# A change to a kernel

A Trainium2 kernel in raw Bass. Each change is traced through the code before it is run; then its result is given, and at the end why.

## The inputs

From the reference program:

~~~python
D_MODEL = 1024
BATCH = 1
SEQ = 512
DEPTH = 2
N_EVEN = (DEPTH + 1) // 2
N_ODD = DEPTH // 2
HGRN_HEADS = 4
HGRN_DK = 128
HGRN_DV = 128
HGRN_QK_WIDTH = HGRN_HEADS * HGRN_DK
HGRN_V_WIDTH = HGRN_HEADS * HGRN_DV
HGRN_CHUNK = 32
S5_WIDTH = D_MODEL // 2
S5_GROUP = 16
S5_GROUPS = S5_WIDTH // S5_GROUP
S5_STATE = 64
EVEN_PROJ = 2 * HGRN_QK_WIDTH + 2 * HGRN_V_WIDTH + S5_WIDTH
EVEN_MIX = HGRN_V_WIDTH + S5_WIDTH
GDN_HEADS = 8
GDN_DK = 128
GDN_DV = 128
GDN_QK = GDN_HEADS * GDN_DK
GDN_V = GDN_HEADS * GDN_DV
GDN_CONV = 4
GDN_CHUNK = 64
ODD_PROJ = 2 * GDN_QK + 2 * GDN_V + 2 * GDN_HEADS
PEER_HEADS = 8
PEER_NKEYS = 128
PEER_EXPERTS = PEER_NKEYS * PEER_NKEYS
PEER_DKEY = 256
PEER_DHALF = PEER_DKEY // 2
PEER_TOPK = 16
PEER_BLOCK = 128
RMS_EPS = 1e-6
L2_EPS = 1e-6
kernel_name = 'hybrid_hgrn2_s5_gdn_peer'
~~~

The reference program's inputs, by name, type and shape:

~~~text
x: float32 [1, 512, 1024]
norm_mix_w: float32 [2, 1024]
norm_ffn_w: float32 [2, 1024]
norm_out_w: float32 [1024]
ev_in_w: float32 [1, 1024, 2560]
ev_out_w: float32 [1, 1024, 1024]
hgrn_lb: float32 [2, 512]
hgrn_gn_w: float32 [1, 128]
s5_a_re: float32 [1, 32, 64]
s5_a_im: float32 [1, 32, 64]
s5_log_dt: float32 [1, 32]
s5_b_re: float32 [1, 32, 64, 16]
s5_b_im: float32 [1, 32, 64, 16]
s5_c_re: float32 [1, 32, 16, 64]
s5_c_im: float32 [1, 32, 16, 64]
s5_d: float32 [1, 32, 16]
s5_glu_w: float32 [1, 512, 512]
od_in_w: float32 [1, 1024, 4112]
od_out_w: float32 [1, 1024, 1024]
gdn_conv_w: float32 [1, 4, 3072]
gdn_a_log: float32 [1, 8]
gdn_dt_bias: float32 [1, 8]
gdn_gn_w: float32 [1, 128]
peer_wq: float32 [2, 1024, 2048]
peer_sub_keys: float32 [2, 2, 128, 128]
peer_u: float32 [2, 16384, 1024]
peer_v: float32 [2, 16384, 1024]
~~~

## The kernel

This version passes the check below. Parts that the changes do not touch are left out, as marked.

~~~python
import math
from contextlib import ExitStack
import concourse.bass as bass
from concourse import mybir
F32 = mybir.dt.float32
I32 = mybir.dt.int32
U32 = mybir.dt.uint32
ALU = mybir.AluOpType
ACT = mybir.ActivationFunctionType
AX = mybir.AxisListType
P = 128
D = 1024
T = 512
DC = D // P
TT = T // P
HG = 4
HC = 32
NCH = T // HC
ST = 16
GH = 8
PH = 8
NK = 128
TOPK = 16
E = NK * NK
EPS = 1e-6
HGRN_SCALE = 128 ** -0.5
GDN_SCALE = 128 ** -0.5
TWO_PI_HI = 6.28125
TWO_PI_LO = 6.283185307179586 - 6.28125
ROUND = 12582912.0
LOWEST = -3.0e38
ROOT_SET = "natural_log_exp_and_others"
NS = 8
NS_LONG = 15
PAIRS = 4
HEADS = PH * TT
GT = 2 * P
ROUNDS = 2 * HEADS
ROUTE_SLOT = 9
NSLOT = 4
SMALL = [("norm_w", 5 * DC), ("s5_are", ST), ("s5_aim", ST), ("s5_ldt", ST), ("s5_d", 4),
         ("lb", 8), ("gn", 2), ("conv", 96), ("ab", 16), ("ba_w", DC * 16), ("keys", 4 * NK)]
SMALL_AT = {}
_at = 0
for _n, _w in SMALL:
    SMALL_AT[_n] = (_at, _w)
    _at += _w
NSMALL = _at
ARENA = 42888
class Chain:
    def __init__(self, eng, sem):
        self.eng, self.sem, self.base, self.k = eng, sem, 0, 0
    def link(self, ins):
        self.k += 1
        ins.then_inc(self.sem, 1)
        self.eng.wait_ge(self.sem, self.base + self.k)
def query_at(gi, q):
    r = (-2, 14, 30, 46)[gi] + q
    return 16 * r + (8 if r == 0 else 9 if r % 8 == 0 and r > 0 else 2)
def head_in_at(g, hd):
    return 13 + 25 * hd if g else (-167, -152, -119, -107)[hd]
def head_at(g, hd):
    return head_in_at(1, hd) + 5 if g else (-139, -132, -112, -100)[hd]
def state_at(g, st):
    return 6 + 7 * st if g else 4 * st - 134
def proj_at(g, x):
    if x[0] != "u":
        return head_in_at(g, x[0]) + 3 * x[1]
    return 1 + 3 * x[1] if g else (-170, -155, -128, -123)[x[1]]
PROJ = [("u", i) for i in range(4)] + [(hd, j) for hd in range(HG) for j in range(4)]
PROJ_N = {(g, x): 20 * g + n for g in range(2) for n, x in enumerate(sorted(PROJ, key=lambda x: proj_at(g, x)))}
def mixed_at(g):
    return state_at(g, ST) + 2
def first_at(m):
    return 16 * (17, 33)[m]
def spread(part):
    raw, at, by = SPREAD[part]
    return lambda t: at + (t - raw) * by
SPREAD = {"even": (1, 8, 1.05), 0: (16 * 17, 16 * 17, 1.0), 1: (16 * 33, 16 * 33, 1.0)}
def back_at(m, p):
    return first_at(m) + 32 + 6 * m + 34 * p
def front_at(m, p):
    return back_at(m, p - 1) + 7 if p else first_at(m) + 11 + 6 * m
def z_at(m, c):
    if m == 0:
        return back_at(0, 3) + (14 + 1.5 * c if c < 3 else 35 + 1.5 * (c - 3))
    return first_at(1) + 11 + (1.5 * c if c < 4 else 9 + 2.5 * (c - 4))
def z_banks(m):
    return (0, 1, 2, 3) if m else (0, 1, 0, 1)
def gated(n):
    return n if n <= 4 else n + 4
def front_step(p):
    return 3 if p else 2.5
def out_at(gi):
    return (0, 126, z_at(0, DC) + 2, back_at(1, 3) + 34)[gi]
LONG_FROM = 46 * TOPK
def slot_of(at):
    return at % NS if at < LONG_FROM else (at - LONG_FROM) % NS_LONG
SLOT_BEFORE, SLOT_USE = {}, {}
_uses = {}
for _i in range(ROUNDS * TOPK):
    _held = _uses.setdefault(slot_of(_i), [])
    SLOT_BEFORE[_i] = _held[-1] if _held else None
    SLOT_USE[_i] = len(_held) + 1
    _held.append(_i)
def block_of(k):
    return 2 * (k // 8) + k % 2
def rows_at(t, i):
    return TOPK * PH * t + (-7, -5.5, -4, -2.5, 0.5, 2, 3.5, 5)[i]
def out_step(gi):
    return (0, 2.5, 1.5, 1.5)[gi]
def out_slot(gi):
    return spread(("even", 0, 1)[gi - 1])
def g_slot(g):
    return spread("even") if g else None
def weight_order():
    todo = []
    for g in range(2):
        for x in PROJ:
            at = x[1] if x[0] == "u" else (8, 4, 12, 16)[x[1]] + x[0]
            todo.append((spread("even")(proj_at(g, x)) if g else proj_at(g, x), 1, "e_mm", PROJ_N[g, x], at))
    for gi in range(4):
        for q in range(PH):
            for c in range(2):
                todo.append((query_at(gi, q) + 1.5 * c, 0, "q_mm", (PH * gi + q) * 2 + c,
                             (28, 84)[gi // 2] + 2 * q + c))
        if gi:
            for c in range(8):
                todo.append((out_slot(gi)(out_at(gi) + out_step(gi) * c), 1, "o_mm", 8 * (gi - 1) + c, (20, 76)[gi // 2] + c))
    for m in range(2):
        for p in range(4):
            for i in range(6):
                todo.append((spread(m)(front_at(m, p) + front_step(p) * i), 1, "m_mm", (4 * m + p) * 6 + i,
                             44 + 8 * (i // 2) + 2 * p + i % 2))
    todo.sort()
    return todo
WROUND = [int(x[0] // TOPK) for x in weight_order()]
WEIGHTS = [x[2:] for x in weight_order()]
WSLOT = {(x[0], x[1]): n for n, x in enumerate(WEIGHTS)}
def side_order():
    todo = [(-10, "q", 0, -1), (-9, "sc", 0, -1), (-8, "q", 0, -2), (-7, "sc", 0, -2), (4.5, "q", 0, 0), (6.7, "sc", 0, 0)]
    for gi in range(4):
        for q in range(PH):
            if gi or q > 1:
                todo += [(query_at(gi, q) + 1.5, "q", gi, q), (query_at(gi, q) + 4.5, "sc", gi, q)]
    for t in range(1, 2 * TT):
        todo += [(rows_at(t, i), "x", t, i) for i in range(8)]
    for t in range(2 * TT):
        todo += [(TOPK * (PH * t + 8) + (6, 7, 8.5)[i], "hy", t, i) for i in range(3)]
    todo.sort()
    return [x[1:] for x in todo]
SIDE = {x: n for n, x in enumerate(side_order())}
SIDE_MM = {}
# ... lines 154 to 157 left out
def states_before(n):
    return 2 * min(n, 4) + max(n - 4, 0)
class Paced:
    def __init__(self, start, steps, slot=None):
        self.start, self.steps, self.slot = start, steps, slot or (lambda t: t)
        self.due = self.slot(start)
    def upto(self, now):
        while self.due <= now:
            step = next(self.steps, None)
            self.due = math.inf if step is None else self.slot(self.start + step)
def trunk(nc, xT, wall, glu_w, s5_b, s5_bt, s5_c, small, uv_tab, out):
    ctx = ExitStack()
    with ctx:
        def sb(name, shape, dt=F32):
            return ctx.enter_context(nc.sbuf_tensor(name, shape, dt))
        def sem(name):
            return ctx.enter_context(nc.semaphore(name))
# ... lines 175 to 189 left out
        xps = [ctx.enter_context(nc.psum_tensor(f"xps{i}", [P, 2, T], F32)) for i in range(2)]
        ps = [xps[i // 2][:, i % 2, :] for i in range(4)]
        ps += [ctx.enter_context(nc.psum_tensor(f"ps{i}", [P, T], F32)) for i in range(4, 8)]
        def region(at, *shape):
            n = 1
            for x in shape:
                n *= x
            assert at + n <= ARENA, (at, n)
            v = arena[:, at:at + n]
            if len(shape) == 2:
                return v.rearrange("p (a b) -> p a b", a=shape[0])
            if len(shape) == 3:
                return v.rearrange("p (a b c) -> p a b c", a=shape[0], b=shape[1])
            return v
        def small_in(name):
            a, w = SMALL_AT[name]
            return consts[:, a:a + w]
# ... lines 207 to 238 left out
        def head_buf(g, hd, i, n=GT):
            at = (40200 if g else 2432 * hd) + GT * i
            return arena[:, at:at + n]
        def head_q(g, hd):
            return head_buf(g, hd, 0)
        def head_cum(g, hd):
            return head_buf(g, hd, 1)
        def head_att(g, hd):
            return head_buf(g, hd, 2)
        def head_key(g, hd):
            return head_buf(g, hd, 4)
        def head_ke(g, hd):
            return head_buf(g, hd, 5)
        def head_kd(g, hd):
            return head_buf(g, hd, 6)
        def head_v(g, hd):
            return head_buf(g, hd, 7)
        def head_gate(g, hd):
            return head_buf(g, hd, 3)
        def head_tok(g, hd):
            return head_buf(g, hd, 4, 2 * GT).rearrange("p (x t d) -> p x t d", x=2, t=2)
        def head_state(g, hd, c):
            return head_buf(g, hd, 6, 7 * P)[:, P * c - P:P * c] if c else hstate[:, hd, :]
        def head_banks(g, hd):
            return (ps[4], ps[5]) if g == 0 and hd % 2 else (ps[0], ps[1])
        def u_bank(g, i):
            return ps[i % 2 if g else 6][:, 0:GT]
        def drive_bank(g, st):
            return ps[2 if g or st % 2 == 0 else 7][:, 0:GT]
        def lane(g, st):
            at = 258 * (st % 2) + 37120 if g else 258 * (st % 8) + 15872
            return arena[:, at:at + 258].rearrange("p (w t) -> p w t", w=2)
        def by_pairs(q):
            return uT[:, q, :].rearrange("p (t e) -> p e t", e=2)
        sc = region(0, PH + 2, 2 * NK)
        xrep = region(2560, 4, D)
        ycur = region(6656, D)
# ... lines 276 to 281 left out
        def pair_row(at, part):
            n = slot_of(at)
            row = ring[:, n, :] if n < NS else ring_more[:, n - NS, :]
            return row[:, D * part:D * part + D]
        def whole_row(at):
            n = slot_of(at)
            return ring[:, n, :] if n < NS else ring_more[:, n - NS, :]
        hm = region(26112, DC, GT)
        raw = [region(28160 + 520 * i, 520) for i in range(3)]
        conv = [region(29720 + T * i, T) for i in range(3)]
        kbT, qdT, vb, invT, negA, inv, lmT, xs, kbe, ktail = (region(31256 + T * i, T) for i in range(10))
        zT = region(36376, GH, GT)
        gstate = region(38424, GH, P)
        maskl = region(39448, 2, 7, P)
        vnew = region(41240, 2, P)
        hsq = [[region(40200 + T * i, T) for i in range(4)], [region(26112 + T * i, T) for i in range(4)],
               [kbT, qdT, vb, negA]]
        mix = [[mixh[:, j, :] for j in range(HG)] + [uT[:, j, :] for j in range(4)], [zT[:, k, :] for k in range(DC)]]
        lowm = mask32
        wdiag = scr[:, 0, 0:GT].rearrange("p (b j c) -> p b j c", b=PAIRS, j=2)
        cand = scr[:, 1, GT:T]
        hot2 = scr[:, 2, 0:GT].rearrange("p (a b) -> p a b", a=TOPK)
        mine = scr[:, 2, 0:P].rearrange("p (x n j) -> p x n j", n=TOPK, j=2)
        hot = scr[:, 2, GT:T].rearrange("p (a b) -> p a b", a=TOPK)
        z_w = [region(28160 + D * c, DC, P) for c in range(DC)]
        z_gate = [region(41496 + T * i, T) for i in range(2)]
        tails = scr[:, 3, 0:72].rearrange("p (i a b) -> p i a b", i=3, b=3)
        trt, nrt = rt[:, 0:GT], rt[:, GT:T]
        swap, place = sel[:, 0:P], sel[:, P:P + 32]
        in_block = sel[:, P + 32:P + 36].rearrange("p (h j) -> p h j", h=2).unsqueeze(2).to_broadcast([P, 2, TOPK, 2])
        na = cols[:, 16:24]
        dec_c, beta_c, kbe_c, tail_c, tot_c, g_c, gt0, gt1 = (
            cols[:, 480 + 16 * i:496 + 16 * i].rearrange("p (t h) -> p t h", t=2) for i in range(8))
        def raw_in(i):
            return raw[i][:, 0:518].rearrange("p (e t) -> p e t", e=2)
        def heads2(x):
            return x.rearrange("p (e t) -> p e t", e=2)
        def tiles4(x):
            return x.rearrange("p (j x) -> p j x", j=4)
        def tl(j):
            return slice(P * j, P * j + P)
        def own_tokens(gi):
            return slice(GT * (gi % 2), GT * (gi % 2) + GT)
        def rcol(i, n, dt=F32):
            return cols[:, i:i + n].bitcast(dt) if dt is not F32 else cols[:, i:i + n]
        top_v = rcol(64, 32).rearrange("p (c k) -> p c k", c=2)
        top_i = rcol(96, 32, U32).rearrange("p (c k) -> p c k", c=2)
        top_f = rcol(128, 32).rearrange("p (c k) -> p c k", c=2)
        sel_v, sel_p = rcol(160, TOPK), rcol(176, TOPK, U32)
        sel_a, sel_b = rcol(192, TOPK, U32), rcol(208, TOPK, U32)
        pos_a, pos_b = rcol(224, TOPK), rcol(240, TOPK)
        exp_a, exp_b = rcol(256, TOPK), rcol(272, TOPK)
        soft_e, soft_m, soft_s = rcol(288, TOPK), rcol(304, 1), rcol(305, 1)
        ids = [rcol(320 + 16 * i, TOPK, U32) for i in range(2)]
        gate = [rcol(352 + 16 * i, TOPK) for i in range(2)]
        dots = [rcol(384 + 16 * i, TOPK) for i in range(2)]
        def score_at(t, q):
            return 2 + q if t % 2 else q % 2
        def in_blocks(x):
            return x.unsqueeze(1).unsqueeze(3).to_broadcast([P, 2, TOPK, 2])
        s = {n: sem(n) for n in (
            "z_loaded", "z_mm", "ba_mm", "beta_ready", "a_abs", "a_ln", "gcol_ready", "dec_mm", "cols_exp",
            "scale_cols", "tail_exp", "raw_ready", "conv_done", "l2_sq", "l2_sum", "l2_root", "l2_done", "v_ready",
            "z_done", "bc_mm", "kb_ready", "gq_exp", "qd_ready", "msk_mm", "lm_exp", "kk_mm", "negA_ready",
            "eye_ready", "ktr_mm", "kt_ready", "vtr_mm", "vb_ready", "qk_mm", "att_ready", "x_mm", "xs_copied",
            "y_mm", "wt_done", "wt_act", "kc_mm", "kc_ready", "vn_mm", "vn_ready", "gds_mm", "gs_ready", "go_done",
            "g_sq", "g_sum", "g_root", "mix1_ready", "out_added", "hsq_ready", "hsum", "h_root", "xn_ready",
            "first_w", "first_mm", "xn_first", "q_first", "rows_mm", "rows_done",
            "q_mm", "m_mm", "o_mm", "side_mm", "side_done", "na_ready",
            "ids_found", "ids_mm", "gate_found",
            "soft_in", "soft_exp", "ids_ready", "dot_done", "v_free", "w_ready",
            "y_copied", "tile_root",
            "tile_normed", "half_normed", "small_loaded", "bc_loaded", "glu_loaded", "out_stored",
            "const_pool", "masks_built", "sq_ready", "sum_ready", "root_ready", "hm_ready", "e_mm", "u_ready",
            "dve_own", "act_own", "pool_own", "s5_theta", "s5_trig_exp", "s5_ctab", "s5_bu", "s5_xy",
            "s5_pr", "s5_y", "ab_ready", "ab_tr", "baw_ready", "k0_mm", "k0_ready", "s5_ysum", "s5_gelu", "s5_glu", "s5_sig", "mixu_ready",
# ... lines 358 to 364 left out
        def s5t(i, w):
            return tab_t[:, i, 0:ST * w].rearrange("p (a b) -> p a b", a=ST)
# ... lines 367 to 370 left out
            def load(n):
                if n >= NSLOT:
                    before = WEIGHTS[n - NSLOT]
                    sp.wait_ge(s[before[0]], before[1] + 1)
                sp.dma_start(wring[:, n % NSLOT, :, :], wall[WEIGHTS[n][2]]).then_inc(w_arrived[n % NSLOT], 16)
# ... lines 376 to 391 left out
            def store(t):
                sp.wait_ge(s["tile_normed"], t - 1)
                sp.dma_start(out[:, :, P * (t - TT):P * (t - TT) + P], ysq).then_inc(s["out_stored"], 16)
            def load_z(chunks):
                for c in chunks:
                    sp.dma_start(z_w[c], wall[68 + c]).then_inc(s["z_loaded"], 16)
# ... lines 398 to 424 left out
        def _(pool):
# ... lines 426 to 442 left out
            def gather(g, k):
                at = g * TOPK + k
                if k == 0:
                    pool.wait_ge(s["ids_ready"], g + 1)
                    if g == 0:
                        pool.wait_ge(s["first_mm"], 4)
# ... lines 449 to 466 left out
        def _(pe):
            def norm_sum(g):
                for k in range(DC):
                    if k % 4 == 0:
                        pe.wait_ge(s["sq_ready"], 2 * g + k // 4 + 1)
                    mm = pe.matmul(ps[(2, 6)[g]][:, 0:GT], mean_d[:, :], (halves, halves1)[g][:, k, :], start=(k == 0),
                                   stop=(k == DC - 1))
                mm.then_inc(s["sum_ready"], 1)
            pe.wait_ge(s["const_pool"], 1)
            norm_sum(0)
            def second_norm():
                pe.wait_ge(s["u_ready"], 4)
                norm_sum(1)
                yield 0
            def weights(stream, count, half, o, rhs, first=True):
                n = WSLOT[stream, count]
                if half == 0:
                    pe.wait_ge(w_arrived[n % NSLOT], 16 * (n // NSLOT + 1))
                for k in range(4 * half, 4 * half + 4):
                    mm = pe.matmul(o, wring[:, n % NSLOT, k, :], rhs[k], start=(first and k == 0),
                                   stop=(k == DC - 1), skip_group_check=True)
                if half:
                    mm.then_inc(s[stream], 1)
            side = ps[7]
            def side_free(key):
                if SIDE[key]:
                    pe.wait_ge(s["side_done"], SIDE[key])
            def query(gi, q, c):
                if c == 0:
                    side_free(("q", gi, q))
                    pe.wait_ge(s["xn_ready"], gi + 1)
                for half in range(2):
                    weights("q_mm", (PH * gi + q) * 2 + c, half, side[:, GT * c:GT * c + GT],
                            [xn[:, k, :] for k in range(DC)])
            def scores(gi, q):
                side_free(("sc", gi, q))
                for j in range(4):
                    mm = pe.matmul(side[:, tl(j)], pq[:, j % 2, tl(j // 2)], keys[:, gi // 2, j % 2, :],
                                   start=(j == 0), stop=(j == 3), skip_group_check=True)
                mm.then_inc(s["side_mm"], 1)
            def first_tile_rows(i):
                pe.wait_ge(s["xn_first"], 1)
                if i >= 2:
                    pe.wait_ge(s["rows_done"], i - 1)
                for k in range(4):
                    for e in range(4):
                        mm = pe.matmul(ps[i % 2][32 * e:32 * e + 32, tl(k)], xn[:, 4 * (i % 2) + k, 32 * (i // 2):32 * (i // 2) + 32],
                                       ident[:, :], start=True, stop=True, skip_group_check=True)
                mm.then_inc(s["rows_mm"], 1)
            def to_rows(t, i):
                side_free(("x", t, i))
                pe.wait_ge(s["xn_ready"], t // 2 + 1)
                at = P * (t % 2) + 32 * (i // 2)
                for k in range(4):
                    for e in range(4):
                        mm = pe.matmul(side[32 * e:32 * e + 32, tl(k)], xn[:, 4 * (i % 2) + k, at:at + 32], ident[:, :],
                                       start=True, stop=True, skip_group_check=True)
                mm.then_inc(s["side_mm"], 1)
            def across(g):
                pe.wait_ge(s["ids_found"], g + 1)
                if g:
                    pe.wait_ge(s["ids_ready"], g)
                    pe.wait_ge(s["gate_found"], g)
                for e in range(4):
                    mm = pe.matmul(ps[6][32 * e:32 * e + 32, 0:2 * TOPK], place,
                                   mine[:, :, 4 * e:4 * e + 4, :].rearrange("p x n j -> p x (n j)"), start=True,
                                   stop=True, skip_group_check=True)
                mm.then_inc(s["ids_mm"], 1)
            def values(g, b):
                at = g * TOPK + 2 * b
                pe.wait_ge(s["w_ready"], 8 * g + b + 1)
                if b == 0 and g and g % PH == 0:
                    pe.wait_ge(s["y_copied"], g // PH)
                for half in range(2):
                    for j in range(2):
                        c = (block_of(2 * b + j) + 2 * half) % 4
                        mm = pe.matmul(ps[4 + half][32 * c:32 * c + 32, :], wdiag[:, b % PAIRS, j, :],
                                       pair_row(at + j, 1)[:, T * half:T * half + T],
                                       start=(g % PH == 0 and b % 4 == 0), stop=False, skip_group_check=True)
                        if half:
                            mm.then_inc(s["v_free"], 1)
            def finish(t, i):
                last = t == 2 * TT - 1
                def residual(i, o):
                    for k in range(4 * i, 4 * i + 4):
                        pe.matmul(o[:, tl(k % 4)], ident[:, :], h[:, k, tl(t % TT)], start=(k % 4 == 0), stop=False,
                                  skip_group_check=True)
                o = ps[0] if last and i == 1 else side
                if not (last and i == 1):
                    side_free(("hy", t, i))
# ... lines 557 to 569 left out
                mm.then_inc(s["side_mm"], 1)
            def proj(g, x, half, o):
                weights("e_mm", PROJ_N[g, x], half, o, [hm[:, k, :] for k in range(DC)])
            def u_rows(g):
# ... lines 574 to 603 left out
                def drive(st):
                    q, jj, n = st // 4, st % 4, ST * g + st
                    r = slice(32 * jj, 32 * jj + 32)
                    if jj == 0:
                        pe.wait_ge(s["u_ready"], 4 * g + q + 1)
                    pe.wait_ge(s["s5_xy"], n)
                    o = drive_bank(g, st)
                    for i in range(2):
                        for e, w in enumerate((baw, bw)):
                            mm = pe.matmul(o[:, tl(i)], w[r, i, q, :], by_pairs(q)[r, e, :], start=(e == 0),
                                           stop=(e == 1), skip_group_check=True)
                    mm.then_inc(s["s5_bu"], 1)
# ... lines 616 to 678 left out
            def head(g, hd):
# ... lines 680 to 717 left out
                pe.matmul(b1[:, 0:GT], mean_h[:, :], head_cum(g, hd), start=True, stop=True).then_inc(s["hg_sum"], 1)
            def first_rows(t, half, chunks):
                banks = ((ps[0], ps[1]), (ps[2], ps[4]))[t]
                for c in chunks:
                    if half == 0:
                        pe.wait_ge(s["first_w"], 16 * (4 if c < 4 else DC))
                    for k in range(4 * half, 4 * half + 4):
                        mm = pe.matmul(banks[c // 4][:, tl(c % 4)], first_w[c][:, k, :], mix[0][k][:, tl(t)],
                                       start=(c % 4 == 0 and k == 0), stop=(k == DC - 1), skip_group_check=True)
                    if half and c % 4 == 3:
                        mm.then_inc(s["first_mm"], 1)
            def first_sum(t):
                for k in range(DC):
                    if k % 4 == 0:
                        pe.wait_ge(s["hsq_ready"], 2 * t + k // 4 + 1)
                    mm = pe.matmul(ps[(3, 5)[t]][:, 0:P], mean_d[:, :], first_sq2[t][:, k, :], start=(k == 0),
                                   stop=(k == DC - 1))
                mm.then_inc(s["hsum"], 1)
            def first_query(hd):
                side_free(("q", 0, -1 - hd))
                pe.wait_ge(s["xn_first"], 1)
                for c in range(2):
                    n = WSLOT["q_mm", 2 * hd + c]
                    pe.wait_ge(w_arrived[n % NSLOT], 16 * (n // NSLOT + 1))
                    for k in range(DC):
                        mm = pe.matmul(side[:, GT * c:GT * c + P], wring[:, n % NSLOT, k, :], xn[:, k, tl(0)],
                                       start=(k == 0), stop=(k == DC - 1), skip_group_check=True)
                mm.then_inc(s["q_first"], 1)
            def first_scores(hd):
                side_free(("sc", 0, -1 - hd))
                for j in range(2):
                    mm = pe.matmul(side[:, tl(j)], pq[:, j, 0:P], keys[:, 0, j, :], start=(j == 0), stop=(j == 1),
                                   skip_group_check=True)
                mm.then_inc(s["side_mm"], 1)
            def two_heads():
                side_free(("q", 0, 0))
                pe.wait_ge(s["xn_ready"], 1)
                for hd in range(2):
                    for c in range(2):
# ... lines 757 to 759 left out
                        for k in range(DC):
                            mm = pe.matmul(side[:, at:at + P], wring[:, n % NSLOT, k, :], xn[:, k, tl(1)],
                                           start=(k == 0), stop=(k == DC - 1), skip_group_check=True)
                        mm.then_inc(s["q_mm"], 1)
                yield 3
                side_free(("sc", 0, 0))
# ... lines 766 to 770 left out
                def part(ks, n):
                    o = ps[(6, 5)[n // 2]][:, GT * (n % 2):GT * (n % 2) + GT]
                    for k in ks:
                        mm = pe.matmul(o, glu_w2[0][:, k, P * n:P * n + P], uT[:, k, :], start=(n % 2 + k == 0),
                                       stop=(k == 3), skip_group_check=True)
                    return mm
# ... lines 777 to 794 left out
            def glu(g):
                pe.wait_ge(s["s5_gelu"], 3)
                pe.wait_ge(s["glu_loaded"], 32)
                for n in range(4):
                    o = ps[2 + n // 2][:, GT * (n % 2):GT * (n % 2) + GT]
                    for k in range(4):
                        mm = pe.matmul(o, glu_w2[1][:, k, P * n:P * n + P], uT[:, k, :], start=(k == 0), stop=(k == 3),
                                       skip_group_check=True)
                    if n % 2:
                        mm.then_inc(s["s5_glu"], 1)
                        if n == 1:
                            yield 1
# ... lines 807 to 1048 left out
            first_sum(1)
            queries = {query_at(gi, q): (gi, q) for gi in range(4) for q in range(PH) if gi or q > 1}
            rows = {rows_at(t, i): (t, i) for t in range(1, 2 * TT) for i in range(8)}
            for r in range(ROUNDS + 1):
                done = r // PH - 1 if r % PH == 0 and r else None
                for x in range(2 * TOPK):
                    k = x / 2
# ... lines 1056 to 1074 left out
        def _(act):
            own = Chain(act, s["act_own"])
            def squares(g):
                act.wait_ge(x_loaded[g], 16)
                for i in range(2):
                    act.activation((halves, halves1)[g][:, 4 * i:4 * i + 4, :], h[:, 4 * i:4 * i + 4, own_tokens(g)],
                                   ACT.Square).then_inc(s["sq_ready"], 1)
            def norm_root(g):
                act.preload_act_table_set(ROOT_SET)
                act.wait_ge(s["sum_ready"], g + 1)
                root = (trt, nrt)[g]
                own.link(act.activation(root, ps[(2, 6)[g]][:, 0:GT], ACT.Ln, bias=eps_col))
                act.activation(root, root, ACT.Exp, scale=-0.5).then_inc(s["root_ready"], 1)
            def second_norm():
                act.wait_ge(s["mixh_ready"], 1)
                squares(1)
                yield 12
                norm_root(1)
            act.wait_ge(s["small_loaded"], 16)
            act.activation(cols[:, 16:32], small_in("s5_ldt"), ACT.Exp).then_inc(s["s5_trig_exp"], 1)
            act.wait_ge(s["const_pool"], 1)
            act.wait_ge(s["masks_built"], 1)
            squares(0)
            act.wait_ge(s["s5_theta"], 2)
            act.activation(cols[:, 32:48], cols[:, 32:48], ACT.Exp).then_inc(s["s5_trig_exp"], 1)
            act.activation(cols[:, 4:12], cols[:, 4:12], ACT.Exp).then_inc(s["s5_trig_exp"], 1)
            act.wait_ge(s["s5_theta"], 3)
            act.activation(cols[:, 416:432], cols[:, 416:432], ACT.Sin)
            act.activation(cols[:, 432:448], cols[:, 432:448], ACT.Sin).then_inc(s["s5_trig_exp"], 1)
            norm_root(0)
            side = ps[7]
            def mark(ins):
                own.k += 1
                ins.then_inc(own.sem, 1)
            def settled():
                act.wait_ge(own.sem, own.base + own.k)
            def query(gi, q):
                act.wait_ge(s["q_mm"], (PH * gi + q) * 2 + 2)
                act.activation(pq, side[:, :].rearrange("p (c t) -> p c t", c=2), ACT.Copy).then_inc(s["side_done"], 1)
            def scores(gi, q):
                act.wait_ge(s["side_mm"], SIDE_MM["sc", gi, q])
                if q > 1:
                    act.wait_ge(s["ids_ready"], 2 * PH * gi + q - 1)
                elif gi:
                    act.wait_ge(s["ids_ready"], 2 * PH * (gi - 1) + PH + q + 1)
                for t in range(2):
                    m = act.activation(sc[:, score_at(t, q), :], side[:, GT * t:GT * t + GT], ACT.Copy)
                m.then_inc(s["side_done"], 1)
            def first_tile_rows(i):
                act.wait_ge(s["rows_mm"], i + 1)
                act.activation(xrep[:, i // 2, T * (i % 2):T * (i % 2) + T], ps[i % 2][:, :],
                               ACT.Copy).then_inc(s["rows_done"], 1)
            def to_rows(t, i):
                act.wait_ge(s["side_mm"], SIDE_MM["x", t, i])
                act.wait_ge(s["dot_done"], PH * TOPK * t - TOPK + 8 * (i // 4) + 7 + i // 2 % 2)
                act.activation(xrep[:, i // 2, T * (i % 2):T * (i % 2) + T], side[:, :],
                               ACT.Copy).then_inc(s["side_done"], 1)
            def soft(g):
                act.wait_ge(s["soft_in"], g + 1)
                act.activation(soft_e, sel_v, ACT.Exp, bias=soft_m, accum_out=soft_s).then_inc(s["soft_exp"], 1)
            def gelus(g, b):
                two = range(2 * b, 2 * b + 2)
                act.wait_ge(s["dot_done"], g * TOPK + 2 * b + 2)
                if 8 * g + b >= PAIRS:
                    act.wait_ge(s["v_free"], 2 * (8 * g + b - PAIRS) + 2)
# ... lines 1140 to 1145 left out
                for n in two:
                    m = act.activation(wdiag[:, b % PAIRS, n % 2, :], wdiag[:, b % PAIRS, n % 2, :], ACT.Copy,
                                       scale=gate[g % 2][:, n:n + 1])
                m.then_inc(s["w_ready"], 1)
            def y_rows(t):
                act.wait_ge(s["v_free"], (t + 1) * PH * TOPK)
                if t > TT:
                    act.wait_ge(s["out_stored"], 16 * (t - TT))
                for i in range(2):
                    m = act.activation(ycur[:, T * i:T * i + T], ps[4 + i][:, :], ACT.Copy)
                m.then_inc(s["y_copied"], 1)
            def finish(t, i):
                act.wait_ge(s["side_mm"], SIDE_MM["hy", t, i])
                if i < 2:
                    src = (ps[0] if t == 2 * TT - 1 and i == 1 else side)[:, :].rearrange("p (k t) -> p k t", k=4)
                    act.activation(h[:, 4 * i:4 * i + 4, tl(t % TT)], src, ACT.Copy)
                    act.activation(ysq[:, 4 * i:4 * i + 4, :], src, ACT.Square).then_inc(s["side_done"], 1)
                else:
# ... lines 1164 to 1166 left out
                    root = trt[:, tl(t % 2)]
                    act.activation(root, side[:, 0:P], ACT.Ln, bias=eps_col).then_inc(s["side_done"], 1)
                    act.wait_ge(s["side_done"], SIDE["hy", t, i] + 1)
                    act.activation(root, root, ACT.Exp, scale=-0.5).then_inc(s["tile_root"], 1)
            def decay_rate():
                act.activation(na, small_in("ab")[:, 0:GH], ACT.Exp).then_inc(s["s5_trig_exp"], 1)
            def u_rows(g):
                for i in range(4):
                    yield proj_at(g, ("u", i)) - proj_at(g, ("u", 0)) + 3
                    act.wait_ge(s["e_mm"], PROJ_N[g, ("u", i)] + 1)
                    act.activation(uT[:, i, :], u_bank(g, i), ACT.Copy).then_inc(s["u_ready"], 1)
            def pair_weights():
                for i in range(2):
                    act.wait_ge(s["ab_tr"], i + 1)
                    act.activation(baw[:, i], ps[(2, 7)[i]][:, :].rearrange("p (q t) -> p q t", q=4),
                                   ACT.Copy).then_inc(s["baw_ready"], 1)
                yield 0
            def head_in(g, hd):
# ... lines 1185 to 1201 left out
                act.wait_ge(s["e_mm"], PROJ_N[g, (hd, 2)] + 1)
                act.activation(head_v(g, hd), b0[:, lo], ACT.Copy).then_inc(s["hg_v"], 1)
                yield 12.5
                act.wait_ge(s["e_mm"], PROJ_N[g, (hd, 3)] + 1)
                act.activation(head_gate(g, hd), b1[:, lo], ACT.Silu).then_inc(s["hg_g"], 1)
            def head(g, hd):
# ... lines 1208 to 1219 left out
                act.wait_ge(s["hg_tr"], n + 1)
                act.activation(head_buf(g, hd, 4, 2 * GT), b1[:, :], ACT.Copy).then_inc(s["hg_trc"], 1)
                yield 15
                act.wait_ge(s["hg_o"], n + 1)
# ... lines 1224 to 1230 left out
            def first_glu():
                act.wait_ge(s["s5_ysum"], 3)
                act.activation(uT[:, 0:3, :], uT[:, 0:3, :], ACT.Gelu).then_inc(s["s5_gelu"], 1)
                yield 12.5
                act.wait_ge(s["s5_ysum"], 4)
                act.activation(uT[:, 3, :], uT[:, 3, :], ACT.Gelu).then_inc(s["s5_gelu"], 1)
                for i in range(2):
                    yield 14 + i
                    act.wait_ge(s["s5_glu"], i + 1)
                    act.activation(sg[:, 2 * i:2 * i + 2, :], heads2(ps[(6, 5)[i]][:, :]),
                                   ACT.Sigmoid).then_inc(s["s5_sig"], 1)
            def first_norm(t):
                for i in range(2):
                    act.wait_ge(s["out_added"], 2 * t + i + 1)
                    act.activation(first_sq2[t][:, 4 * i:4 * i + 4, :], h[:, 4 * i:4 * i + 4, tl(t)],
                                   ACT.Square).then_inc(s["hsq_ready"], 1)
                act.preload_act_table_set(ROOT_SET)
                act.wait_ge(s["hsum"], t + 1)
                act.wait_ge(s["hm_ready"], 4)
                own.link(act.activation(nrt[:, tl(t)], ps[(3, 5)[t]][:, 0:P], ACT.Ln, bias=eps_col))
                act.activation(nrt[:, tl(t)], nrt[:, tl(t)], ACT.Exp, scale=-0.5).then_inc(s["h_root"], 1)
            def first_query(hd):
                act.wait_ge(s["q_first"], hd + 1)
                act.activation(pq[:, :, 0:P], side[:, :].rearrange("p (c t) -> p c t", c=2)[:, :, 0:P],
                               ACT.Copy).then_inc(s["side_done"], 1)
            def first_scores(hd):
                act.wait_ge(s["side_mm"], SIDE_MM["sc", 0, -1 - hd])
                act.activation(sc[:, hd, :], side[:, 0:GT], ACT.Copy).then_inc(s["side_done"], 1)
            def two_heads():
                act.wait_ge(s["q_mm"], 4)
                act.activation(pq, side[:, :].rearrange("p (c t) -> p c t", c=2), ACT.Copy).then_inc(s["side_done"], 1)
                yield 1.5
                act.wait_ge(s["side_mm"], SIDE_MM["sc", 0, 0])
                act.activation(sc[:, 2:4, :], side[:, :].rearrange("p (g k) -> p g k", g=2),
                               ACT.Copy).then_inc(s["side_done"], 1)
            def glu(g):
                act.wait_ge(s["s5_ysum"], 8)
                act.activation(uT, uT, ACT.Gelu).then_inc(s["s5_gelu"], 1)
                for i in range(2):
                    yield 2.5 + i
                    act.wait_ge(s["s5_glu"], 2 * g + i + 1)
                    act.activation(sg[:, 2 * i:2 * i + 2, :], heads2(ps[2 + i][:, :]),
                                   ACT.Sigmoid).then_inc(s["s5_sig"], 1)
# ... lines 1274 to 1323 left out
            def z_in(m):
                for i in range(4):
                    yield z_at(m, 2 * i + 1) - z_at(m, 0) + 1.5
                    act.wait_ge(s["z_mm"], 8 * m + 2 * i + 2)
                    if m:
                        act.wait_ge(s["o_mm"], 16)
                        dst = zT[:, 2 * i:2 * i + 2, :]
                    else:
                        if i >= 2:
                            act.wait_ge(s["mix1_ready"], 4 + i - 1)
                        dst = heads2(z_gate[i % 2])
                    act.activation(dst, heads2(ps[z_banks(m)[i]][:, :]), ACT.Silu).then_inc(s["z_done"], 1)
            def back(m, p):
# ... lines 1337 to 1369 left out
                for l in range(1, 7):
                    yield 7.5 + 3 * (l - 1)
                    act.wait_ge(s["x_mm"], 7 * n + l + 1)
                    act.activation(xs, ps[2][:, :], ACT.Copy).then_inc(s["xs_copied"], 1)
                    if l == 5:
                        yield 8.5 + 3 * (l - 1)
# ... lines 1376 to 1381 left out
                    if l == 6:
                        yield 8.5 + 3 * (l - 1)
                        act.wait_ge(s["y_mm"], 6 * n + l)
                        act.activation(tiles4(invT)[0:64, :, 64:P], tiles4(ps[2][:, :])[0:64, :, 64:P],
                                       ACT.Copy).then_inc(s["wt_act"], 1)
                yield 26
                act.wait_ge(s["kc_mm"], n + 1)
                act.activation(kbT, ps[3][:, :], ACT.Copy, scale=-1.0).then_inc(s["kc_ready"], 1)
                for t in range(2):
                    if t or m:
                        yield (29 if t else 26) + m
                    act.wait_ge(s["vn_mm"], 2 * n + t + 1)
                    act.activation(vnew, heads2(ps[2][:, 0:GT]), ACT.Copy).then_inc(s["vn_ready"], 1)
                yield 30.5 + m / 2
                act.wait_ge(s["go_done"], n + 1)
# ... lines 1397 to 1402 left out
            def out_rows(gi):
                z = out_step(gi)
                for i in range(4):
                    yield 2 * z * i + z + 3
                    act.wait_ge(s["out_added"], 4 * gi + i + 1)
                    act.activation(heads2(hsq[gi - 1][i]), h[:, 2 * i:2 * i + 2, own_tokens(gi)],
                                   ACT.Square).then_inc(s["hsq_ready"], 1)
                yield 8 * z + 5.5
                act.preload_act_table_set(ROOT_SET)
                act.wait_ge(s["hsum"], gi + 2)
                own.link(act.activation(nrt, ps[2][:, 0:GT], ACT.Ln, bias=eps_col))
                act.activation(nrt, nrt, ACT.Exp, scale=-0.5).then_inc(s["h_root"], 1)
# ... lines 1415 to 1466 left out
        def _(dve):
# ... lines 1468 to 1485 left out
            def norm_apply(n, root, src, dst, ks):
                for k in ks:
                    m = stt(dst[:, k, :], src[:, k, :], norm_w[:, n, k:k + 1], root, ALU.mult, ALU.mult)
                return m
# ... lines 1490 to 1526 left out
            def mixer_in(g):
                dve.wait_ge(s["root_ready"], g + 1)
                if g:
                    dve.wait_ge(s["e_mm"], 20)
                for i in range(2):
                    norm_apply(0, (trt, nrt)[g], h[:, :, own_tokens(g)], hm,
                               range(4 * i, 4 * i + 4)).then_inc(s["hm_ready"], 1)
# ... lines 1534 to 1570 left out
            def spread32(x):
                return x.unsqueeze(2).to_broadcast([P, ST, 32])
            def times(re, im, x_re, x_im):
                for n, (x, y) in enumerate(((re, x_re), (im, x_im), (re, x_im), (im, x_re))):
                    mm = tt(prod[n], x, spread32(y), ALU.mult)
                link(mm)
# ... lines 1577 to 1611 left out
                def total(q):
                    dve.wait_ge(s["s5_y"], ST * g + 4 * q + 4)
                    stt(by_pairs(q), by_pairs(q), small_in("s5_d")[:, q:q + 1], heads2(ps[3][:, 0:GT]), ALU.mult,
                        ALU.add).then_inc(s["s5_ysum"], 1)
# ... lines 1616 to 1667 left out
            def head(g, hd):
                n = 4 * g + hd
                b0, b1 = head_banks(g, hd)
                cum, kd, ke, key, Q = (x(g, hd) for x in (head_cum, head_kd, head_ke, head_key, head_q))
                chunks = cum.rearrange("p (c l) -> p c l", l=HC)
                yield 0.5
# ... lines 1674 to 1681 left out
                stt(Q, Q, HGRN_SCALE, head_att(g, hd), ALU.mult, ALU.mult)
                tt(ke, key, ke, ALU.mult).then_inc(s["hg_qk"], 1)
                yield 4
                dve.wait_ge(s["hg_exp"], 2 * n + 2)
                tt(kd, key, kd, ALU.mult).then_inc(s["hg_kd"], 1)
                yield 6.5
                dve.wait_ge(s["hg_att"], n + 1)
# ... lines 1689 to 1707 left out
                dve.wait_ge(s["hg_root"], n + 1)
                mark(stt(key, b0[:, 0:GT], gn_col[:, 0:1], ke, ALU.mult, ALU.mult))
                settled()
                tt(mixh[:, hd, :], key, head_gate(g, hd), ALU.mult).then_inc(s["mixh_ready"], 1)
            def glu(g):
                yield 4
                for i in range(2):
                    dve.wait_ge(s["s5_sig"], 2 * g + (2 if g else i + 1))
                    x = uT[:, 2 * i:2 * i + 2, :]
                    mm = tt(x, x, sg[:, 2 * i:2 * i + 2, :], ALU.mult)
                    if i or g == 0:
                        mm.then_inc(s["mixu_ready"], 1)
                if g == 0:
                    mixer_in(1)
            def first_added(t):
                banks = ((ps[0], ps[1]), (ps[2], ps[4]))[t]
                for i in range(2):
                    dve.wait_ge(s["first_mm"], 2 * t + i + 1)
                    x = h[:, 4 * i:4 * i + 4, tl(t)]
                    tt(x, x, tiles4(banks[i][:, :]), ALU.add).then_inc(s["out_added"], 1)
            def first_apply(t):
                dve.wait_ge(s["h_root"], t + 1)
                dve.wait_ge(s["out_added"], 2 * t + 2)
                norm_apply(1, nrt[:, tl(t)], h[:, :, tl(t)], xn[:, :, tl(t)],
                           range(DC)).then_inc(s[("xn_first", "xn_ready")[t]], 1)
            def mark(ins):
                own.k += 1
                ins.then_inc(own.sem, 1)
            def settled():
                dve.wait_ge(own.sem, own.base + own.k)
            def route(g):
                keyed = sc[:, score_at(g // PH, g % PH), :].rearrange("p (c k) -> p c k", c=2)
                dve.wait_ge(s["side_done"], SIDE["sc", g // (2 * PH), {0: -1, 1: -2, PH: 0, PH + 1: 0}.get(g, g % PH)] + 1)
                for lo in (0, 8):
                    for c in range(2):
                        m = dve.max(top_v[:, c, lo:lo + 8], keyed[:, c, :])
                    mark(m)
                    yield
                    settled()
                    for c in range(2):
                        m = dve.max_index(top_i[:, c, lo:lo + 8], top_v[:, c, lo:lo + 8], keyed[:, c, :])
                    mark(m)
                    yield
                    settled()
                    if lo == 0:
                        for c in range(2):
                            m = dve.match_replace(keyed[:, c, :], top_v[:, c, 0:8], keyed[:, c, :], LOWEST)
                        mark(m)
                        yield
                        settled()
# ... lines 1758 to 1803 left out
                settled()
                mark(stt(exp_a, exp_a, float(NK), exp_b, ALU.mult, ALU.add))
                yield
                settled()
# ... lines 1808 to 1814 left out
            def across(g):
                dve.wait_ge(s["ids_mm"], g + 1)
                ts(ids[g % 2], ps[6][:, 0:TOPK], float(g // HEADS * E), None, ALU.add).then_inc(s["ids_ready"], 1)
                dve.tensor_copy(gate[g % 2], ps[6][:, TOPK:2 * TOPK]).then_inc(s["gate_found"], 1)
            def dot(g, k):
                at = g * TOPK + k
                if g == 0 and k % 8 < 2:
                    dve.wait_ge(s["rows_done"], 2 * block_of(k) + 2)
                elif g % PH == 0 and k % 8 < 2:
                    dve.wait_ge(s["side_done"], SIDE["x", g // PH, 2 * block_of(k) + 1] + 1)
                dve.wait_ge(arrived[slot_of(at)], 16 * SLOT_USE[at])
                u = pair_row(at, 0)
                dve.tensor_tensor_reduce(u, u, xrep[:, block_of(k), :], 1.0, 0.0, ALU.mult, ALU.add,
                                         dots[g % 2][:, k:k + 1]).then_inc(s["dot_done"], 1)
# ... lines 1829 to 1913 left out
            def update(dst, mask, src):
                return dve.copy_predicated(tiles4(dst), mask.bitcast(U32).unsqueeze(1).to_broadcast([P, 4, P]),
                                           tiles4(src))
# ... lines 1917 to 1964 left out
            def z_in(m):
                for i in range(4):
                    yield max(z_at(0, 2 * i + 1) + 2, back_at(0, 3) + 33.5) - z_at(0, 0)
                    dve.wait_ge(s["z_done"], i + 1)
                    dve.wait_ge(s["mix1_ready"], 4 + i)
                    z = zT[:, 2 * i:2 * i + 2, :]
                    tt(z, z, heads2(z_gate[i % 2]), ALU.mult).then_inc(s["mix1_ready"], 1)
# ... lines 1972 to 2031 left out
def host_layout(i):
    import numpy as np
    f = {k: np.asarray(v) for k, v in i.items()}
    def chunks(w):
        k, n = w.shape
        return w.reshape(k // P, P, n // P, P).transpose(2, 1, 0, 3)
    def rows(w, c):
        return np.moveaxis(w.reshape((c, P) + w.shape[1:]), 0, 1)
# ... lines 2040 to 2054 left out
    ab = np.tile(np.concatenate([f["gdn_a_log"][0], f["gdn_dt_bias"][0]]), (P, 1))
# ... lines 2056 to 2074 left out
def kernel(**inputs):
# ... lines 2076 to 2080 left out
    args = [nc.dram_tensor(n, a.shape, mybir.dt.from_np(a.dtype), kind="ExternalInput").ap()
            for n, a in arrays.items()]
    out = nc.dram_tensor("out", (P, DC, T), F32, kind="ExternalOutput").ap()
# ... lines 2084 to 2088 left out
~~~

## The check

Each version is built for the chip and then run in the instruction-level simulator with its race detector on. The run must end, and the outputs must be finite and agree with the reference within bounds. A version can fail by a data race, a semaphore race, a deadlock, NaN or inf, wrong values, a read of memory that it has not written, or a refusal by the build. The simulator fills memory that was never written with NaN and refuses most reads of bytes that still belong to an earlier tile.

## Change 1, to the kernel above

~~~diff
--- before.py
+++ after.py
@@ -54,9 +54,14 @@
         self.k += 1
         ins.then_inc(self.sem, 1)
         self.eng.wait_ge(self.sem, self.base + self.k)
+QUERY_AT = {1: (226, 242, 265, 270, 201, 210, 219, 235), 2: (482, 499, 521, 526, 488, 493, 531, 536)}
 def query_at(gi, q):
+    if gi in QUERY_AT:
+        return QUERY_AT[gi][q]
     r = (-2, 14, 30, 46)[gi] + q
     return 16 * r + (8 if r == 0 else 9 if r % 8 == 0 and r > 0 else 2)
+def kept_apart(gi, q):
+    return gi in QUERY_AT and q >= 4
 def head_in_at(g, hd):
     return 13 + 25 * hd if g else (-167, -152, -119, -107)[hd]
 def head_at(g, hd):
@@ -305,6 +310,7 @@
         hot = scr[:, 2, GT:T].rearrange("p (a b) -> p a b", a=TOPK)
         z_w = [region(28160 + D * c, DC, P) for c in range(DC)]
         z_gate = [region(41496 + T * i, T) for i in range(2)]
+        sc_apart = region(41496, 4, 2 * NK)
         tails = scr[:, 3, 0:72].rearrange("p (i a b) -> p i a b", i=3, b=3)
         trt, nrt = rt[:, 0:GT], rt[:, GT:T]
         swap, place = sel[:, 0:P], sel[:, P:P + 32]
@@ -335,8 +341,10 @@
         ids = [rcol(320 + 16 * i, TOPK, U32) for i in range(2)]
         gate = [rcol(352 + 16 * i, TOPK) for i in range(2)]
         dots = [rcol(384 + 16 * i, TOPK) for i in range(2)]
-        def score_at(t, q):
-            return 2 + q if t % 2 else q % 2
+        def score_rows(t, q):
+            if t % 2 == 0 and kept_apart(t // 2, q):
+                return sc_apart[:, q - 4, :]
+            return sc[:, 2 + q if t % 2 else q % 2, :]
         def in_blocks(x):
             return x.unsqueeze(1).unsqueeze(3).to_broadcast([P, 2, TOPK, 2])
         s = {n: sem(n) for n in (
@@ -1113,12 +1121,14 @@
                 act.activation(pq, side[:, :].rearrange("p (c t) -> p c t", c=2), ACT.Copy).then_inc(s["side_done"], 1)
             def scores(gi, q):
                 act.wait_ge(s["side_mm"], SIDE_MM["sc", gi, q])
-                if q > 1:
+                if kept_apart(gi, q):
+                    act.wait_ge(s["ids_ready"], 2 * PH * gi - PH + q + 1)
+                elif q > 1:
                     act.wait_ge(s["ids_ready"], 2 * PH * gi + q - 1)
                 elif gi:
                     act.wait_ge(s["ids_ready"], 2 * PH * (gi - 1) + PH + q + 1)
                 for t in range(2):
-                    m = act.activation(sc[:, score_at(t, q), :], side[:, GT * t:GT * t + GT], ACT.Copy)
+                    m = act.activation(score_rows(2 * gi + t, q), side[:, GT * t:GT * t + GT], ACT.Copy)
                 m.then_inc(s["side_done"], 1)
             def first_tile_rows(i):
                 act.wait_ge(s["rows_mm"], i + 1)
@@ -1736,7 +1746,7 @@
             def settled():
                 dve.wait_ge(own.sem, own.base + own.k)
             def route(g):
-                keyed = sc[:, score_at(g // PH, g % PH), :].rearrange("p (c k) -> p c k", c=2)
+                keyed = score_rows(g // PH, g % PH).rearrange("p (c k) -> p c k", c=2)
                 dve.wait_ge(s["side_done"], SIDE["sc", g // (2 * PH), {0: -1, 1: -2, PH: 0, PH + 1: 0}.get(g, g % PH)] + 1)
                 for lo in (0, 8):
                     for c in range(2):
~~~

### Trace

1. Hunks in diff order.
   - `QUERY_AT` replaces the issue times of the queries of gi 1 and 2; `kept_apart` is true for gi 1 and 2 with q 4..7. `query_at` feeds `weight_order`, `side_order` and the PE dictionary `queries`.
   - `sc_apart = region(41496, 4, 2 * NK)` is a new view of the arena.
   - `score_rows(t, q)` replaces `score_at`, choosing `sc_apart` or `sc`.
   - Act's `scores` gets a new `ids_ready` threshold for kept-apart heads and writes through `score_rows`.
   - `route` on the Vector queue reads through `score_rows`.

2. Space and legality of `sc_apart`. It covers words 41496 to 41496 + 4·256 = 42520, below `ARENA = 42888`, so the `region` assert holds. Each row is 256 words; act writes `[P, GT]` with GT = 256 and `route` views it as two halves of 128. Act's input is `side` in PSUM and the output is fp32 SBUF, both legal.

3. Do the arena neighbours collide?
   - `vnew` ends at 41240 + 256 = 41496, so it only touches the boundary.
   - `head_buf` with g = 1 starts at 40200 and its states reach 42632, but these belong to the even part. The last `head_at(1, 3)` is 93, about 105 after `spread("even")`.
   - `hsq[0]` is 40200..42248. It is written by act in `out_rows(1)`, read by PE, and act then waits on `hsum` before the norm that leads to `xn_ready`. The gi = 1 queries wait on `xn_ready` ≥ 2, so those reads are finished.
   - `z_gate` is exactly 41496..42520, written in `z_in(0)` at about 420 to 445. `z_in` and `route` have left-out lines, but the gi = 2 scores follow `xn_ready` of gi = 2, which depends on `mix1_ready`.

   For gi = 1 the last reader is `route(23)`, whose schedule is partly unseen; the printed lines decide nothing against it.

4. The `ids_ready` threshold for kept-apart heads. For (1, 4): 16 − 8 + 4 + 1 = 13, so route 12 has finished, and that was the last reader of `sc` row 2 + 4 = 6, which the t = 1 copy overwrites. For (1, 7): 16, so route 15 is done, row 9. For (2, 4): 29, beyond route 28 on row 6 and route 20 on apart row 0. These waits protect both copies. At position 201 the schedule is in round 12, and the threshold itself asks only for earlier groups.

5. The issue order of gi = 1. Sorted times give q4 at 201, q5 at 210, q6 at 219, q0 at 226, q7 at 235, q1 at 242, q2 at 265, q3 at 270. For gi = 2: q0 482, q4 488, q5 493, q1 499, q2 521, q3 526, q6 531, q7 536. PE picks by time: `queries = {query_at(gi, q): (gi, q) ...}`. Previously times rose with q, so the order of heads was the numeric order.

6. Does anything count in numeric order? `SIDE` is an index into the sorted `side_order()`, and `PROJ_N` is an index into sorted projections; these follow time. `SIDE_MM` is filled in left-out lines. The query stream is different. PE uses
   `weights("q_mm", (PH * gi + q) * 2 + c, ...)`, ending in `mm.then_inc(s[stream], 1)`: each finished chunk adds one, whichever head it is. Act uses
   `act.wait_ge(s["q_mm"], (PH * gi + q) * 2 + 2)`, a number that assumes all lower-numbered heads came first. No diff hunk changes it.

7. Value of `q_mm` before gi = 1. `two_heads` increments in its `c` loop for two heads: 4. `first_query` increments `q_first` instead. Heads 2..7 of gi = 0, at 8 to 82, add 2 each: 12. The total is 16, and all of these precede 201.

8. First trip of gi = 1. PE issues `query(1, 4)`, both chunks, and `q_mm` goes 16 → 18. Act's `query(1, 4)` waits for (8 + 4)·2 + 2 = 26. In the old order the first head was q0, with threshold (8 + 0)·2 + 2 = 18, which was met exactly.

9. Can PE supply the missing eight increments while act waits? The next side work of this head is `scores(1, 4)`, which starts with `side_free(("sc", 1, 4))`, a wait for `side_done` ≥ `SIDE["sc", 1, 4]`. That index counts the entry ("q", 1, 4), whose `side_done` increment comes only from act's copy to `pq` in the blocked `query(1, 4)`. The printed `side_done` increments are all on act, one per side entry, and act's instruction stream sits at the wait for 26. Even the next query, (1, 5), waits on `side_free(("q", 1, 5))`, a still higher index. So PE stops with `q_mm` at 18 and act stops wanting 26: a cycle.

10. Could another incrementer raise `q_mm`? The printed increments are in `weights` and in PE's `two_heads`; both run on PE's one stream. `two_heads` belongs to heads 0 and 1 of gi = 0, already counted. None remains.

11. The weight ring has the same numeric assumption. `load(n)` waits `sp.wait_ge(s[before[0]], before[1] + 1)`. With `before = ("q_mm", 24, ...)` for head (1, 4) chunk 0, it asks for 25 while the semaphore stands at 18. `WSLOT` follows the sorted order, so the ring slots match, but the reuse wait does not. SP would stall there as well, starving later weights of every stream.

12. For gi = 2 the fault would recur at (2, 4): heads done are 32/2 + 1 = 17, so with q4 `q_mm` is 36, while act asks (16 + 4)·2 + 2 = 42. It is never reached.

13. Weighing. The arena reuse and the `ids_ready` thresholds show no failure in the printed lines. The `q_mm` mismatch is met on every schedule, since it is fixed arithmetic: 18 against 26, with PE held by `side_done` behind the same act wait. For the engine model, the Trainium skill's architecture page states that engines have their own instruction streams and synchronize only through semaphores, and its hang page names unsatisfiable waits as a usual cause of a hang. A race through an early threshold would need heads with smaller numbers issued late (such as (1, 0) after 24), but the stall at the first gi = 1 head comes before it. The forecast is a deadlock at the first query of gi = 1.

Verdict before the run: it deadlocks (chance of passing: 3 in 100).

### Result

The version deadlocked.

~~~text
DeadlockException: Deadlock detected!
simulate(): machine quiescent with 53 timeline(s) still parked — deadlock:
  core 0 I-1316: parked on SemWait { wait: SyncWait { sync_type: semaphore, id: 174, ant_name: Some("v_free"), wait_mode: sem_ge_imm, wait_value: Some(206), wait_reg: None }, receive_overhead_ns: 8 }
  core 0 I-14431: parked on SemWait { wait: SyncWait { sync_type: semaphore, id: 161, ant_name: Some("q_mm"), wait_mode: sem_ge_imm, wait_value: Some(26), wait_reg: None }, receive_overhead_ns: 8 }
  core 0 I-203: parked on SemWait { wait: SyncWait { sync_type: semaphore, id: 161, ant_name: Some("q_mm"), wait_mode: sem_ge_imm, wait_value: Some(25), wait_reg: None }, receive_overhead_ns: 0 }
  core 0 I-21259: parked on SemWait { wait: SyncWait { sync_type: semaphore, id: 239, ant_name: Some("arrived4"), wait_mode: sem_ge_imm, wait_value: Some(432), wait_reg: None }, receive_overhead_ns: 7 }
[cut]
~~~

## Trying a fix

Steps 8, 9 and 11 found it: the message's `q_mm` 26 is act's `query(1, 4)`, and 25 is SP's reuse wait in `load`. Both counts need the query's issue rank, used for the weight order, PE's lookup and act's wait alike.

~~~diff
--- before.py
+++ after.py
@@ -61,4 +61,5 @@
     r = (-2, 14, 30, 46)[gi] + q
     return 16 * r + (8 if r == 0 else 9 if r % 8 == 0 and r > 0 else 2)
+QUERY_N = {x: n for n, x in enumerate(sorted([(gi, q) for gi in range(4) for q in range(PH)], key=lambda x: query_at(*x)))}
 def kept_apart(gi, q):
     return gi in QUERY_AT and q >= 4
@@ -128,5 +129,5 @@
         for q in range(PH):
             for c in range(2):
-                todo.append((query_at(gi, q) + 1.5 * c, 0, "q_mm", (PH * gi + q) * 2 + c,
+                todo.append((query_at(gi, q) + 1.5 * c, 0, "q_mm", QUERY_N[gi, q] * 2 + c,
                              (28, 84)[gi // 2] + 2 * q + c))
         if gi:
@@ -505,5 +506,5 @@
                     pe.wait_ge(s["xn_ready"], gi + 1)
                 for half in range(2):
-                    weights("q_mm", (PH * gi + q) * 2 + c, half, side[:, GT * c:GT * c + GT],
+                    weights("q_mm", QUERY_N[gi, q] * 2 + c, half, side[:, GT * c:GT * c + GT],
                             [xn[:, k, :] for k in range(DC)])
             def scores(gi, q):
@@ -1118,5 +1119,5 @@
                 act.wait_ge(own.sem, own.base + own.k)
             def query(gi, q):
-                act.wait_ge(s["q_mm"], (PH * gi + q) * 2 + 2)
+                act.wait_ge(s["q_mm"], QUERY_N[gi, q] * 2 + 2)
                 act.activation(pq, side[:, :].rearrange("p (c t) -> p c t", c=2), ACT.Copy).then_inc(s["side_done"], 1)
             def scores(gi, q):
~~~

Query (1, 4) gets rank 8, so act waits for 18 and SP for 17 on its first chunk, both of which PE supplies. Ranks in gi 0 and 3 stay numeric, so `two_heads` and `first_query` keep their slots, and the wall indices do not change. The stall may have hidden a fault in left-out lines: another numeric `q_mm` wait, or an arena tenant under `sc_apart`. The printed thresholds and spacing hold, so a pass is likely. Chance of passing: 84 in 100.

The patched version passed the check.

The patched version passed, as forecast, so both the stall at `query(1, 4)` and the SP ring wait are gone; it was not run on a chip. The patch cures the fault: it adds no wait and gives up neither the new issue times nor `sc_apart`. That `two_heads` keeps its weight slots rested partly on left-out lines. The four hunks ran only together, so none is proven alone.

## Why change 1 failed

The rule comes from the code: a counting wait must ask for at least the increments issued up to and including the work it waits for, counted in issue order, and for no more than can arrive while the waiting engine stands at that wait. Before the change `query_at` rose with gi and q, so a head's own index and its place in the issue order were the same number, and every printed `q_mm` wait was right by that coincidence. On a chip the same waits could never be met (not run).

The trace in hindsight. Step 8 decided it, with steps 9 and 10 closing the cycle and step 11 finding the second wait. Step 12's aside holds as well: the sixteen heads before gi = 2 give 32 increments, q0 at 482 makes 17 heads done, and q4 at 488 brings `q_mm` to 36, against 42. Steps 3 and 6 met left-out lines and said so. The patched version keeps `sc_apart` and its thresholds unchanged, so the arena doubt of step 3 is settled, and the `ids_ready` thresholds of step 4 are borne out, for the check only.

To carry over. When a change reorders the issue of work whose completions raise one counting semaphore, recompute every wait threshold, ring-reuse waits included, from the new issue order rather than from the item's own index.
